# A change to a kernel

A Trainium2 kernel in Tile for eight cores. Each change is traced through the code before it is run; then its result is given, and at the end why.

## The inputs

From the reference program:

~~~python
D_MODEL = 2048
BATCH = 1
SEQ = 256
DEPTH = 2
PLE_DIM = 256
D_A = D_MODEL // 2
A_GROUPS = 8
CONV_A_WIDTH = 31
D_B = D_MODEL // 2
RG_HEADS = 8
RG_HEAD_DIM = D_B // RG_HEADS
CONV_B_WIDTH = 4
RG_C = 8.0
SB_HEADS = 16
SB_HEAD_DIM = D_MODEL // SB_HEADS
BLOCK_Q = 128
D_FF = 4 * D_MODEL
N_EVEN = (DEPTH + 1) // 2
N_ODD = DEPTH // 2
EPS = 1e-6
D_IN_REC = 2 * D_A + 2 * D_B
kernel_name = "hybrid_conformer_rglru_stickbreaking_trunk"
_drawn_inputs = setup_float32
def setup_float32(seed: int = 0) -> dict:
    key = jax.random.key(0)
    ks = jax.random.split(key, 32)
    f32 = jnp.float32
    nrm = lambda k, shape, fan_in: jax.random.normal(k, shape, f32) * (fan_in ** -0.5)
    gain = lambda k, shape: 1.0 + 0.05 * jax.random.normal(k, shape, f32)
    small = lambda k, shape: 0.02 * jax.random.normal(k, shape, f32)
    a_c = jax.random.uniform(ks[16], (N_EVEN, D_B), f32, 0.9, 0.999)
    a0 = a_c ** (1.0 / RG_C)
    rg_lambda = jnp.log(a0) - jnp.log1p(-a0)
    return {
        "x": jax.random.normal(ks[0], (BATCH, SEQ, D_MODEL), f32),
        "p": jax.random.normal(ks[1], (DEPTH, BATCH, SEQ, PLE_DIM), f32),
        "norm_mix_g": gain(ks[2], (DEPTH, D_MODEL)),
        "norm_mlp_g": gain(ks[3], (DEPTH, D_MODEL)),
        "norm_ple_g": gain(ks[4], (DEPTH, D_MODEL)),
        "norm_f_g": gain(ks[5], (D_MODEL,)),
        "w_in_rec": nrm(ks[6], (N_EVEN, D_MODEL, D_IN_REC), D_MODEL),
        "conv_a_w": nrm(ks[7], (N_EVEN, CONV_A_WIDTH, D_A), CONV_A_WIDTH),
        "conv_a_b": small(ks[8], (N_EVEN, D_A)),
        "ln_a_g": gain(ks[9], (N_EVEN, D_A)),
        "ln_a_b": small(ks[10], (N_EVEN, D_A)),
        "conv_b_w": nrm(ks[11], (N_EVEN, CONV_B_WIDTH, D_B), CONV_B_WIDTH),
        "conv_b_b": small(ks[12], (N_EVEN, D_B)),
        "w_rg_a": nrm(ks[13], (N_EVEN, RG_HEADS, RG_HEAD_DIM, RG_HEAD_DIM), RG_HEAD_DIM),
        "b_rg_a": small(ks[14], (N_EVEN, D_B)),
        "w_rg_x": nrm(ks[15], (N_EVEN, RG_HEADS, RG_HEAD_DIM, RG_HEAD_DIM), RG_HEAD_DIM),
        "b_rg_x": small(ks[17], (N_EVEN, D_B)),
        "rg_lambda": rg_lambda,
        "w_out_rec": nrm(ks[18], (N_EVEN, D_A + D_B, D_MODEL), D_A + D_B),
        "w_qkv": nrm(ks[19], (N_ODD, D_MODEL, 3 * D_MODEL), D_MODEL),
        "w_o_attn": nrm(ks[20], (N_ODD, D_MODEL, D_MODEL), D_MODEL),
        "w_mlp_up": nrm(ks[21], (DEPTH, D_MODEL, D_FF), D_MODEL),
        "w_mlp_down": nrm(ks[22], (DEPTH, D_FF, D_MODEL), D_FF),
        "w_ple_proj": nrm(ks[23], (DEPTH, PLE_DIM, D_MODEL), PLE_DIM),
        "w_ple_gate": nrm(ks[24], (DEPTH, D_MODEL, D_MODEL), D_MODEL),
    }
def setup_float32(seed=0):
    import zlib
    import numpy as np
    out = dict(_drawn_inputs(seed))
    spreads = {}
    factors = {'norm_ple_g': 7.326, 'conv_a_b': 3.157, 'ln_a_b': 6.832, 'b_rg_a': 52.824, 'b_rg_x': 29.04}
    for name, (base, spread) in spreads.items():
        noise = np.random.default_rng([zlib.crc32(name.encode()), seed]).standard_normal(out[name].shape)
        drawn = base * np.exp(spread * noise) if base else spread * noise
        out[name] = __import__('jax').numpy.asarray(drawn.astype(out[name].dtype))
    for name, factor in factors.items():
        out[name] = (out[name] * factor).astype(out[name].dtype)
    return out
def setup_inputs():
    return {k: jnp.asarray(v).astype(jnp.bfloat16) for k, v in setup_float32(0).items()}
~~~

## The kernel

This version passes the check below.

~~~python
from concourse import mybir
import concourse.bass as bass
from concourse import masks
ACT = mybir.ActivationFunctionType
ALU = mybir.AluOpType
AX = mybir.AxisListType
BF = mybir.dt.bfloat16
F32 = mybir.dt.float32
C8 = ("core_a", "core_b", "hbm")
G8 = [list(range(8))]
EPS = 1e-6
def input_shard_spec():
    return {
        "x": (None, None, "core_a"),
        "norm_mix_g": (None, "core_a"),
        "w_in_rec": (None, "core_a", ("core_b", "hbm")),
        "norm_mlp_g": (None, C8),
        "norm_ple_g": (None, C8),
        "norm_f_g": (C8,),
        "conv_a_w": (None, None, C8),
        "conv_a_b": (None, C8),
        "ln_a_g": (None, C8),
        "ln_a_b": (None, C8),
        "conv_b_w": (None, None, C8),
        "conv_b_b": (None, C8),
        "w_rg_a": (None, C8, None, None),
        "b_rg_a": (None, C8),
        "w_rg_x": (None, C8, None, None),
        "b_rg_x": (None, C8),
        "rg_lambda": (None, C8),
        "w_out_rec": (None, None, C8),
        "w_o_attn": (None, None, C8),
        "w_mlp_up": (None, None, C8),
        "w_ple_proj": (None, None, C8),
        "w_ple_gate": (None, None, C8),
    }
class K:
    def __init__(self, tc, ins, outs, pools, cc):
        self.tc, self.nc, self.ins, self.outs = tc, tc.nc, ins, outs
        self.p, self.pmm, self.ptp, self.psm, self.pacc = pools
        self.cc = cc
        self.wq = []
        self.gate = None
        self.stream = []
        self.semi = 0
    def t(self, shape, dt, name, tag=None):
        return self.p.tile(shape, dt, name=name, tag=tag or name)
    def ps(self, name, dt=F32, pool=None):
        pool = pool or self.pmm
        n = 512 if dt == F32 else 1024
        return pool.tile([128, n], dt, name=name, tag=pool.name)
    def mm(self, out, lhsT, rhs, first=True, last=True):
        return self.nc.tensor.matmul(out, lhsT=lhsT, rhs=rhs, start=first, stop=last)
    def after(self, d, prev):
        self.tc.add_manual_dep(
            d.ins, prev.ins.name,
            mybir.DependencyInfo(mybir.DependencyClass.Sync, mybir.DependencyReason.DATA),
            reason="weight stream order")
    def wload(self, out, in_, inflight=4):
        d = self.nc.sync.dma_start(out=out, in_=in_)
        if self.gate is not None:
            self.after(d, self.gate)
        if len(self.wq) >= inflight:
            self.after(d, self.wq[-inflight])
        self.wq.append(d)
        return d
    def add(self, name, tag, shape, src, store, pieces=4):
        st = {}
        kk = shape[1] // pieces
        for i in range(pieces):
            def go(i=i):
                if i == 0:
                    st["w"] = self.t(shape, BF, name, tag=tag) if tag is None or isinstance(tag, str) else tag
                    store.append(st["w"])
                a, b = i * kk, (i + 1) * kk
                self.wload(st["w"][:, a:b], src(a, b) if callable(src) else src[:, a:b])
            self.stream.append(go)
    def extra(self, fn):
        self.stream.append(fn)
    def pump(self, n):
        for _ in range(min(n, len(self.stream))):
            self.stream.pop(0)()
    def wload2(self, out, in_, n=4):
        kk = out.shape[1] // n
        for i in range(n):
            self.wload(out[:, i * kk:(i + 1) * kk], in_[:, i * kk:(i + 1) * kk])
    def sem(self):
        s = self.cc.sems[self.semi]
        self.semi += 1
        return s
    def gather(self, dst, src):
        s = self.sem()
        inc = self.cc.remote_dma_broadcast_einops(dst, src, remote_sem=s, repeat="R p f -> S p R f")
        self.cc.wait_inc(s, inc, acquire=[dst])
    def a2a(self, dst, src):
        s = self.sem()
        inc = self.cc.remote_dma_broadcast_einops(dst, src, remote_sem=s, rearrange="R p S f -> S p R f")
        self.cc.wait_inc(s, inc, acquire=[dst])
def kernel(tc, ins, outs):
    nc = tc.nc
    with (
        tc.sbuf_pool(name="sb", bufs=1) as p,
        tc.tile_pool(name="mm", bufs=4, space=bass.MemoryType.PSUM) as pmm,
        tc.tile_pool(name="tp", bufs=1, space=bass.MemoryType.PSUM) as ptp,
        tc.tile_pool(name="sm", bufs=1, space=bass.MemoryType.PSUM) as psm,
        tc.tile_pool(name="acc", bufs=2, space=bass.MemoryType.PSUM) as pacc,
    ):
        def mk(shape, dt, name):
            return p.tile(shape, dt, name=name, tag=name)
        XA = [mk([128, 8, 256], BF, f"xa{h}") for h in range(2)]
        XB = [mk([128, 8, 256], BF, f"xb{h}") for h in range(2)]
        RS = [mk([128, 8, 256], BF, f"rs{h}") for h in range(2)]
        BW = mk([128, 16, 256], BF, "bw")
        WQ = [mk([128, 16, 256], BF, f"wq{i}") for i in range(2)]
        P0 = mk([128, 8, 256], BF, "p0")
        XST = mk([128, 8, 2], F32, "xst")
        LNS = [mk([128, 8, 2], F32, f"lns{h}") for h in range(2)]
        ST = {(n, h): mk([128, 8, 1], F32, f"st{n}{h}") for n in ("h1", "h2", "h3", "h4", "h5", "h6") for h in range(2)}
        shared = [t[:] for t in XA + XB + RS + LNS + WQ + [BW, P0, XST]] + [t[:] for t in ST.values()]
        with tc.collective(replica_groups=G8, shared_outs=shared, sems=44) as cc:
            with tc.manual_schedule():
                body(K(tc, ins, outs, (p, pmm, ptp, psm, pacc), cc), XA, XB, RS, LNS, ST, BW, WQ, P0, XST)
def body(k, XA, XB, RS, LNS, ST, BW, WQ, P0, XST):
    nc, tc, ins = k.nc, k.tc, k.ins
    V, A, P, T = nc.vector, nc.scalar, nc.gpsimd, nc.tensor
    H2 = range(2)
    x = ins["x"]
    xn = k.t([128, 2, 1024], BF, "xn", tag="wqkv2")
    lam = k.t([128, 1], BF, "lam")
    prow0 = k.t([8, 128], BF, "prow0")
    prowA = k.t([35, 128], BF, "prowA")
    k.wload(xn[:, 0, :], x[0, 0:128, :])
    A.dma_start(out=lam[:], in_=ins["rg_lambda"].rearrange("o n -> n o"))
    A.dma_start(out=prow0[:], in_=ins["norm_mix_g"][0, :].rearrange("(r n) -> r n", n=128))
    A.dma_start(out=prowA[0:31, :], in_=ins["conv_a_w"][0])
    k.wload(xn[:, 1, :], x[0, 128:256, :])
    A.dma_start(out=prowA[31:35, :], in_=ins["conv_b_w"][0])
    identb = k.t([128, 128], BF, "identb")
    identf = k.t([128, 128], F32, "identf")
    onesb = k.t([128, 1], BF, "onesb")
    onesc = k.t([128, 1], F32, "onesc")
    onesm = k.t([128, 256], F32, "onesm")
    lneps = k.t([128, 2], F32, "lneps")
    mlow = k.t([128, 128], F32, "mlow")
    mupp = k.t([128, 128], F32, "mupp")
    masks.make_identity(nc, identb[:])
    wcount = [0]
    def warmup(n):
        wcount[0] += 1
        warm = k.ps(f"warm{wcount[0]}", F32, k.psm)
        for _ in range(n):
            k.mm(warm[:, 0:128], identb[:], identb[:])
    warmup(10)
    V.tensor_copy(identf[:], identb[:])
    V.memset(onesb[:], 1.0)
    V.memset(onesc[:], 1.0)
    V.memset(onesm[:], 1.0)
    V.memset(lneps[:, 0:1], 0.0)
    V.memset(lneps[:, 1:2], EPS / 8)
    neghalf = k.t([128, 1], F32, "neghalf")
    negone = k.t([128, 1], F32, "negone")
    V.memset(neghalf[:], -0.5)
    V.memset(negone[:], -1.0)
    yaP = k.t([128, 30 + 256], BF, "yaP")
    xrP = k.t([128, 4 + 256], BF, "xrP")
    V.memset(yaP[:, 0:30], 0.0)
    V.memset(xrP[:, 0:4], 0.0)
    winv = ins["w_in_rec"][0].rearrange("(k q) n -> q k n", q=128)
    win = [k.t([128, 4, 1024], BF, f"win{i}", tag=f"up{i + 2}") for i in H2]
    for kk in range(8):
        k.wload(win[kk // 4][:, kk % 4, :], winv[:, kk, :])
    prowB = k.t([6, 128], BF, "prowB")
    prowG = k.t([10, 128], BF, "prowG")
    xo = k.t([128, 2, 256], BF, "xo")
    pn = k.t([128, 2, 2, 256], BF, "pn", tag="jk")
    wpj = [k.t([128, 2, 256], BF, f"wpj{l}") for l in range(2)]
    wrg = k.t([128, 2, 128], BF, "wrg")
    gfb = k.t([128, 256], BF, "gfb")
    for i, nme in enumerate(["conv_a_b", "ln_a_g", "ln_a_b", "conv_b_b", "b_rg_a", "b_rg_x"]):
        P.dma_start(out=prowB[i:i + 1, :], in_=ins[nme][:, :])
    P.dma_start(out=wrg[:, 0, :], in_=ins["w_rg_a"][0, 0])
    P.dma_start(out=wrg[:, 1, :], in_=ins["w_rg_x"][0, 0])
    def wcol(src, name, store, tag=None):
        k.add(name, tag, [128, 16, 256], src.rearrange("(k q) n -> q k n", q=128), store)
    wout, up, dn, wg, wqkv, wo = [], ([], []), ([], []), [], [], []
    wcol(ins["w_out_rec"][0], "wout", wout, tag=BW)
    k.pump(3)
    pid = nc.sync.partition_id()
    own = (pid % 4) * 256
    def wup(l, store):
        for j in range(4):
            k.add(f"up{l}_{j}", f"up{j}", [128, 16, 256], ins["w_mlp_up"][l].rearrange("(k q) n -> q k n", q=128)[:, :, j * 256:(j + 1) * 256], store)
    def wdown0(store):
        v = ins["w_mlp_down"][0].rearrange("(k q) n -> q k n", q=128)
        for j in range(4):
            k.add(f"dn0_{j}", f"dn{j}", [128, 8, 512], lambda a, b, j=j: v[:, bass.ds(pid * 8 + a, b - a), j * 512:(j + 1) * 512], store)
    def wdown1(store):
        v = ins["w_mlp_down"][1].rearrange("(R u q) n -> q R u n", R=8, q=128)
        for j in range(4):
            k.add(f"dn1_{j}", f"dn{j}", [128, 16, 256], lambda a, b, j=j: v[:, a % 8:a % 8 + b - a, 2 * j + a // 8, bass.ds(pid * 256, 256)], store)
    k.extra(lambda: nc.sync.dma_start(out=prowG[8:10, :], in_=ins["norm_mix_g"][1, bass.ds(own, 256)].rearrange("(c n) -> c n", n=128)))
    k.extra(lambda: nc.sync.dma_start(out=xo[:], in_=x[0, :, bass.ds(own, 256)].rearrange("(h t) n -> t h n", t=128)))
    wup(0, up[0])
    wdown0(dn[0])
    wcol(ins["w_ple_gate"][0], "wg0", wg)
    for l in range(2):
        k.extra(lambda l=l: k.wload(pn[:, l], ins["p"][l, 0].rearrange("(h t) n -> t h n", t=128)))
        k.extra(lambda l=l: k.wload(wpj[l][:], ins["w_ple_proj"][l].rearrange("(k q) n -> q k n", q=128)))
    qkvv = ins["w_qkv"][0].rearrange("(k q) (g n) -> q k g n", q=128, g=3)
    for g in range(3):
        k.add(f"wqkv{g}", WQ[g] if g < 2 else None, [128, 16, 256], qkvv[:, :, g, bass.ds(pid * 256, 256)], wqkv)
    wcol(ins["w_o_attn"][0], "wo", wo)
    wup(1, up[1])
    wdown1(dn[1])
    wcol(ins["w_ple_gate"][1], "wg1", wg, tag=BW)
    c8 = k.t([128, 2], F32, "c8")
    xs = k.t([128, 4], F32, "xs")
    xsp = k.t([128, 2], F32, "xsp")
    rx = k.t([128, 2], F32, "rx")
    junk = k.t([128, 512], BF, "junk", tag="part0")
    junk2 = k.t([128, 512], BF, "junk2", tag="part1")
    A.activation(c8[:, 0:1], lam[:], ACT.Softplus, scale=-1.0)
    def xsq(h):
        A.activation(junk[:, 0:512], xn[:, h, 0:512], ACT.Square, scale=8192 ** -0.5, accum_out=xs[:, 2 * h:2 * h + 1])
    def xstat(h):
        V.scalar_tensor_tensor(junk2[:], xn[:, h, 512:1024], 1.0 / 8192, xn[:, h, 512:1024], op0=ALU.mult, op1=ALU.mult, accum_out=xs[:, 2 * h + 1:2 * h + 2])
    for h in H2:
        xstat(h)
    groups = [(V, 0, 4), (A, 4, 4)]
    pxt = [k.ps(f"pxt{b}", BF, k.pacc) for b in H2]
    def xtrans(h):
        for b, (_, k0, n) in enumerate(groups):
            for i in range(n):
                kk = k0 + i
                T.transpose(pxt[b][:, i * 256 + h * 128:i * 256 + h * 128 + 128], xn[:, h, kk * 128:(kk + 1) * 128], identb[:])
    g0 = k.t([128, 8], F32, "g0")
    parAb = k.t([128, 35], BF, "parAb")
    pt = k.ps("pt0", BF, k.ptp)
    xtrans(0)
    T.transpose(pt[:, 0:8], prow0[:], identb[0:8, 0:8])
    xtrans(1)
    V.tensor_copy(g0[:], pt[:, 0:8])
    dga = k.t([128, 31, 128], BF, "dga", tag="wo")
    dgb = k.t([128, 4, 128], BF, "dgb")
    dgt = k.t([128, 2], BF, "dgt")
    def diags(dst, a, n):
        P.affine_select(out=dst, in_=parAb[:, a:a + n].unsqueeze(2).to_broadcast([128, n, 128]), compare_op=ALU.is_equal, fill=0.0, base=0, pattern=[[0, n], [-1, 128]], channel_multiplier=1)
    xT = k.t([128, 8, 256], BF, "xT", tag="wg0")
    for i in range(4):
        for b, (e, k0, n) in enumerate(groups):
            kk = k0 + i
            src = pxt[b][:, i * 256:(i + 1) * 256]
            if e is V:
                V.tensor_scalar(xT[:, kk, :], src, g0[:, kk:kk + 1], None, op0=ALU.mult)
            else:
                A.activation(xT[:, kk, :], src, ACT.Copy, scale=g0[:, kk:kk + 1])
    xsq(0)
    xsq(1)
    V.tensor_scalar(c8[:, 1:2], c8[:, 0:1], -4.0, None, op0=ALU.mult)
    V.tensor_scalar(c8[:, 0:1], c8[:, 0:1], 4.0, None, op0=ALU.mult)
    A.activation(dgt[:, 1:2], lam[:], ACT.Exp, scale=0.0)
    def bcast(val, name, n=1, pool=None):
        pb = k.ps("pb_" + name, F32, pool or k.psm)
        for i in range(n):
            k.mm(pb[:, i * 128:(i + 1) * 128], val[:, i:i + 1].to_broadcast([128, 128]), identf[:])
        return pb
    pu = [[k.ps(f"pu{h}{c}") for c in range(2)] for h in H2]
    upay = k.t([128, 2, 8, 128], BF, "upay", tag="dn3")
    UR = [RS[h][:].rearrange("p r n -> p (r n)")[:, 0:1024].rearrange("p (r n) -> p r n", r=8) for h in H2]
    def umm(h, kk):
        for c in range(2):
            k.mm(pu[h][c][:], xT[:, kk, h * 128:(h + 1) * 128], win[kk // 4][:, kk % 4, c * 512:(c + 1) * 512], kk == 0, kk == 7)
    def usend(h):
        A.activation(upay[:, h, 4:8, :].rearrange("p s n -> p (s n)"), pu[h][1][:], ACT.Copy, scale=rx[:, h:h + 1])
        k.gate = V.tensor_scalar(upay[:, h, 0:4, :].rearrange("p s n -> p (s n)"), pu[h][0][:], rx[:, h:h + 1], None, op0=ALU.mult)
        s = k.sem()
        inc = k.cc.remote_dma_broadcast_einops(UR[h], upay[:, h], remote_sem=s, rearrange="R p S f -> S p R f")
        k.cc.wait_inc(s, inc, acquire=[UR[h]])
    for h, kk in ((0, 0), (1, 0), (0, 1), (1, 1)):
        umm(h, kk)
    pt2 = k.ps("pt2", BF, k.psm)
    T.transpose(pt2[:, 0:35], prowA[:], identb[0:35, 0:35])
    V.tensor_copy(parAb[:], pt2[:, 0:35])
    for h in H2:
        V.scalar_tensor_tensor(xsp[:, h:h + 1], xs[:, 2 * h:2 * h + 1], EPS / 8, xs[:, 2 * h + 1:2 * h + 2], op0=ALU.add, op1=ALU.add)
    k.gather(XST[:], xsp[:])
    diags(dgb[:], 31, 4)
    diags(dga[:, 0:16], 0, 16)
    V.tensor_reduce(xs[:, 0:2], XST[:].rearrange("p r s -> p s r"), op=ALU.add, axis=AX.X)
    P.tensor_tensor(rx[:], xs[:, 0:2], neghalf[:].to_broadcast([128, 2]), op=ALU.pow)
    diags(dga[:, 16:31], 16, 15)
    for h, kk in ((0, 2), (1, 2), (0, 3), (0, 4), (1, 3), (0, 5), (0, 6), (0, 7)):
        umm(h, kk)
    usend(0)
    k.pump(3)
    parB = k.t([128, 6], F32, "parB")
    parG = k.t([128, 10], F32, "parG")
    parH = k.t([128, 6], F32, "parH")
    pt = k.ps("pt1", BF, k.ptp)
    T.transpose(pt[:, 0:6], prowB[:], identb[0:6, 0:6])
    V.tensor_copy(parB[:], pt[:, 0:6])
    V.tensor_scalar(parH[:], parB[:], 0.5, None, op0=ALU.mult)
    for kk in range(4, 7):
        umm(1, kk)
    def pc(i):
        return parB[:, i:i + 1] if i < 6 else parG[:, i - 6:i - 5]
    ya = [k.t([128, 128], F32, f"ya{h}") for h in H2]
    yq = [k.t([128, 128], BF, f"yq{h}") for h in H2]
    lnp = [k.t([128, 2], F32, f"lnp{h}") for h in H2]
    buf = {n: k.t([128, 256], F32, n, tag=t) for n, t in (("sg", "as0"), ("xcf", "ap0"), ("sA", "am1"), ("sB", "gk1"), ("th", "gk0"), ("gq", "gt1"), ("gr", "gt0"), ("hs", "ap1"), ("rg1", "as1"))}
    rg0 = k.t([128, 256], F32, "rg0", tag="part0")
    xcb = k.t([128, 256], BF, "xcb")
    hc = [slice(0, 128), slice(128, 256)]
    def B(n, h):
        return buf[n][:, hc[h]]
    pra, prr, pcb, pca, pgt = {}, {}, {}, {}, {}
    def recv(h):
        prr[h] = k.ps(f"prr{h}", F32, k.pacc)
        pra[h] = k.ps(f"pra{h}", F32, k.pacc)
        def turned(dst, g):
            for i in range(2):
                k.mm(dst, UR[h][:, g + 4 * i, :], identb[:], i == 0, i == 1)
        turned(prr[h][:, 0:128], 2)
        V.tensor_copy(xrP[:, 4 + h * 128:132 + h * 128], prr[h][:, hc[0]])
        pga = k.ps(f"pga{h}", F32, k.psm)
        turned(pga[:, 0:128], 1)
        A.activation(B("sg", h), pga[:, 0:128], ACT.Tanh, scale=0.5)
        turned(pra[h][:, 0:128], 0)
        turned(pra[h][:, 256:384], 3)
    def gated(h):
        V.scalar_tensor_tensor(yaP[:, 30 + h * 128:158 + h * 128], B("sg", h), 1.0, pra[h][:, 0:128], op0=ALU.add, op1=ALU.mult)
    def conv_b(h):
        pcb[h] = k.ps(f"pcb{h}")
        for i in range(4):
            k.mm(pcb[h][:, 0:128], dgb[:, i, :], xrP[:, h * 128 + i + 1:h * 128 + i + 129], i == 0, i == 3)
        V.tensor_scalar(xcb[:, hc[h]], pcb[h][:, 0:128], pc(3), None, op0=ALU.add)
        A.copy(B("gr", h), pra[h][:, 256:384])
        A.activation(B("xcf", h), pcb[h][:, 0:128], ACT.Identity, scale=0.5, bias=parH[:, 3:4])
    def conv_a(h, a, b):
        if a == 0:
            pca[h] = k.ps(f"pca{h}")
        for i in range(a, b):
            k.mm(pca[h][:, 0:128], dga[:, i, :], yaP[:, h * 128 + i:h * 128 + i + 128], i == 0, i == 30)
    def gates(h, part=None, ps=None):
        if part != 1:
            ps = k.ps(f"pgt{h}")
            for j in range(2):
                k.mm(ps[:, hc[j]], wrg[:, j, :], xcb[:, hc[h]])
        if part == 0:
            return ps
        A.activation(rg0[:, hc[h]], ps[:, hc[0]], ACT.Tanh, scale=0.5, bias=parH[:, 4:5])
        A.activation(B("sA", h), rg0[:, hc[h]], ACT.Exp, scale=c8[:, 1:2], bias=c8[:, 1:2])
        A.activation(B("th", h), rg0[:, hc[h]], ACT.Tanh, scale=c8[:, 0:1], bias=c8[:, 0:1])
        A.activation(B("rg1", h), ps[:, hc[1]], ACT.Tanh, scale=0.5, bias=parH[:, 5:6])
    def gelu_a(h):
        V.scalar_tensor_tensor(B("gq", h), B("gr", h), 0.044715, B("gr", h), op0=ALU.mult, op1=ALU.mult)
        V.scalar_tensor_tensor(B("gq", h), B("gq", h), 1.0, B("gr", h), op0=ALU.add, op1=ALU.mult)
    def gelu_p(h):
        P.tensor_tensor(B("gq", h), B("gr", h), B("gr", h), op=ALU.mult)
        P.tensor_scalar(B("gq", h), B("gq", h), 0.044715, 1.0, op0=ALU.mult, op1=ALU.add)
        P.tensor_tensor(B("gq", h), B("gq", h), B("gr", h), op=ALU.mult)
    def gelu_t(h):
        A.activation(B("gq", h), B("gq", h), ACT.Tanh, scale=0.7978845608028654)
    def lru(h, i):
        if i == 1:
            V.scalar_tensor_tensor(B("xcf", h), B("rg1", h), 1.0, B("xcf", h), op0=ALU.add, op1=ALU.mult)
            return
        V.tensor_tensor(B("sB", h), B("sA", h), B("sA", h), op=ALU.mult)
        V.scalar_tensor_tensor(B("th", h), B("sB", h), 1.0, B("th", h), op0=ALU.add, op1=ALU.mult)
    def root(h):
        A.activation(dgt[:, 1:2], lam[:], ACT.Sqrt, scale=0.0)
        A.activation(B("th", h), B("th", h), ACT.Sqrt)
        A.activation(dgt[:, 0:1], lam[:], ACT.Exp, scale=0.0)
    def scan(h):
        V.tensor_tensor(B("xcf", h), B("xcf", h), B("th", h), op=ALU.mult)
        V.tensor_tensor_scan(B("hs", h), B("sA", h), B("xcf", h), buf["hs"][:, 127:128] if h else 0.0, op0=ALU.mult, op1=ALU.add)
    ypay = [k.t([128, 2, 128], BF, f"ypay{h}", tag=f"pay{h}") for h in H2]
    def ymul(h):
        V.scalar_tensor_tensor(B("gr", h), B("gq", h), 1.0, B("gr", h), op0=ALU.add, op1=ALU.mult)
        V.scalar_tensor_tensor(ypay[h][:, 1, :], B("gr", h), 0.5, B("hs", h), op0=ALU.mult, op1=ALU.mult)
    def conv_ev(h):
        V.tensor_scalar(ya[h][:], pca[h][:, 0:128], 0.5, pc(0), op0=ALU.mult, op1=ALU.add)
        V.tensor_tensor(yq[h][:], ya[h][:], ya[h][:], op=ALU.mult)
    def ln_send(h):
        pl = k.ps(f"pls{h}")
        k.mm(pl[:, 0:1], ya[h][:], onesc[:])
        k.mm(pl[:, 1:2], yq[h][:], onesb[:])
        k.gate = V.scalar_tensor_tensor(lnp[h][:], pl[:, 0:2], 1.0 / 1024, lneps[:], op0=ALU.mult, op1=ALU.add)
        k.gather(LNS[h][:], lnp[h][:])
    s_ = [k.t([128, 2], F32, f"lnr{h}") for h in H2]
    q_ = [k.t([128, 1], F32, f"lnq{h}") for h in H2]
    m_ = [k.t([128, 1], F32, f"lnm{h}") for h in H2]
    z_ = [k.t([128, 128], F32, f"lnz{h}") for h in H2]
    pln = {}
    lnv = [k.t([128, 128], F32, f"lnv{h}", tag=f"hT{h}b") for h in H2]
    def ln_col(h, i, val, pool):
        pln[h, i] = k.ps(f"pln{h}{i}", F32, pool)
        k.mm(pln[h, i][:, 0:128], val.to_broadcast([128, 128]), identf[:])
    def ln_a(h):
        V.tensor_reduce(s_[h][:], LNS[h][:].rearrange("p r s -> p s r"), op=ALU.add, axis=AX.X)
        V.scalar_tensor_tensor(m_[h][:], s_[h][:, 0:1], s_[h][:, 0:1], s_[h][:, 1:2], op0=ALU.mult, op1=ALU.subtract)
        V.tensor_scalar(m_[h][:], m_[h][:], -1.0, EPS, op0=ALU.mult, op1=ALU.max)
        P.tensor_tensor(q_[h][:], m_[h][:], neghalf[:], op=ALU.pow)
        ln_col(h, 0, s_[h][:, 0:1], k.ptp)
    def ln_b(h):
        ln_col(h, 1, q_[h][:, 0:1], k.psm)
    def ln_z(h):
        z = z_[h]
        V.tensor_tensor(z[:], z[:], pln[h, 1][:, 0:128], op=ALU.mult)
        A.activation(B("sg", h), z[:], ACT.Tanh, bias=parH[:, 2:3], scale=parH[:, 1:2])
    def ln_c(h):
        V.tensor_tensor(z_[h][:], ya[h][:], pln[h, 0][:, 0:128], op=ALU.subtract)
    def ln_o(h):
        z, v = z_[h], lnv[h]
        V.tensor_scalar(v[:], z[:], parH[:, 1:2], parH[:, 2:3], op0=ALU.mult, op1=ALU.add)
        k.gate = V.scalar_tensor_tensor(ypay[h][:, 0, :], B("sg", h), 1.0, v[:], op0=ALU.add, op1=ALU.mult)
    def ysend(h):
        k.gather(XA[h][:], ypay[h][:].rearrange("p c t -> p (c t)"))
    umm(1, 7)
    usend(1)
    k.pump(4)
    recv(0)
    gated(0)
    P.dma_start(out=prowG[0:4, :], in_=ins["norm_mlp_g"].rearrange("l (c n) -> (l c) n", n=128))
    P.dma_start(out=prowG[4:8, :], in_=ins["norm_ple_g"].rearrange("l (c n) -> (l c) n", n=128))
    masks.make_lower_triangular(nc, mlow[:], 1.0, diag=False)
    conv_b(0)
    conv_a(0, 0, 10)
    gates(0)
    conv_a(0, 10, 24)
    gelu_a(0)
    gelu_t(0)
    recv(1)
    lru(0, 0)
    conv_a(0, 24, 31)
    conv_ev(0)
    gated(1)
    root(0)
    ln_send(0)
    lru(0, 1)
    conv_b(1)
    k.pump(4)
    conv_a(1, 0, 8)
    ps_g = gates(1, 0)
    scan(0)
    conv_a(1, 8, 22)
    ln_a(0)
    ymul(0)
    ln_c(0)
    gates(1, 1, ps_g)
    gelu_p(1)
    conv_a(1, 22, 31)
    ln_b(0)
    conv_ev(1)
    ln_z(0)
    ln_send(1)
    hT = [k.t([128, 2, 128], F32, f"hT0_{h}", tag=f"hT{h}a") for h in H2]
    pto = k.ps("pto", BF, k.pacc)
    for h in H2:
        for c in range(2):
            T.transpose(pto[:, h * 256 + c * 128:h * 256 + (c + 1) * 128], xo[:, h, c * 128:(c + 1) * 128], identb[:])
    pt = k.ps("pt3", BF, k.pacc)
    T.transpose(pt[:, 0:10], prowG[:], identb[0:10, 0:10])
    ln_o(0)
    ysend(0)
    k.pump(2)
    warmup(16)
    lru(1, 0)
    root(1)
    ln_a(1)
    lru(1, 1)
    ln_c(1)
    V.tensor_copy(parG[:], pt[:, 0:10])
    scan(1)
    V.tensor_copy(hT[0][:].rearrange("p c t -> p (c t)"), pto[:, 0:256])
    gelu_t(1)
    ln_b(1)
    ln_z(1)
    ymul(1)
    ln_o(1)
    ysend(1)
    V.tensor_copy(hT[1][:].rearrange("p c t -> p (c t)"), pto[:, 256:512])
    V.tensor_scalar(mupp[:], mlow[:], -1.0, 1.0, op0=ALU.mult, op1=ALU.add)
    pT = [k.t([128, 2, 256], BF, f"pT{l}") for l in range(2)]
    projT = k.t([128, 2, 256], F32, "projT")
    projK = k.t([128, 2, 256], F32, "projK")
    projG = k.t([128, 2, 256], F32, "projG")
    def p_trans(l):
        pt = k.ps(f"ptp{l}", BF, k.ptp)
        for c in range(2):
            for h in H2:
                T.transpose(pt[:, c * 256 + h * 128:c * 256 + h * 128 + 128], pn[:, l, h, c * 128:(c + 1) * 128], identb[:])
        V.tensor_copy(pT[l][:].rearrange("p c t -> p (c t)"), pt[:, 0:512])
    def p_proj(l):
        ps = k.ps(f"pj{l}")
        for j in range(2):
            for kk in range(2):
                if l == 0:
                    k.mm(ps[:, j * 256:(j + 1) * 256], wpj[0][:, kk, j * 128:(j + 1) * 128], pT[0][:, kk, :], kk == 0, kk == 1)
                else:
                    k.mm(ps[:, j * 256:(j + 1) * 256], pT[1][:, kk, j * 128:(j + 1) * 128], wpj[1][:, kk, :], kk == 0, kk == 1)
        A.copy((projT, projK)[l][:].rearrange("p c t -> p (c t)"), ps[:, 0:512])
    def p_gain():
        for h in H2:
            V.tensor_tensor(projG[:, h, :], projK[:, h, :], gfb[:], op=ALU.mult)
    GM = {"h1": 6, "h2": 10, "h3": 14, "h4": 8, "h5": 12}
    def scaled(h, nm):
        hg = k.t([128, 2, 128], F32, f"hg{nm}{h}", tag=f"hg{h}")
        for c in range(2):
            A.activation(hg[:, c, :], hT[h][:, c, :], ACT.Copy, scale=pc(GM[nm] + c))
        return hg
    def send_c(h, nm, c, delta, dst, hg, st):
        if c == 0:
            st["pay"] = k.t([128, 2, 128], BF, f"pay{nm}{h}", tag=f"pay{h}")
            st["new"] = k.t([128, 2, 128], F32, f"hT{nm}{h}", tag=f"hT{h}" + ("b" if nm in ("h1", "h3", "h5") else "a"))
            st["sq"] = k.t([128, 2, 128], BF, f"sq{nm}{h}", tag=f"sq{h}")
        pay, new, sq = st["pay"], st["new"], st["sq"]
        d = V.scalar_tensor_tensor(pay[:, c, :], delta, pc(GM[nm] + c), hg[:, c, :], op0=ALU.mult, op1=ALU.add)
        if c == 0:
            k.gate = d
        else:
            k.gather(dst[:], pay[:].rearrange("p c t -> p (c t)"))
        V.tensor_tensor(new[:, c, :], delta, hT[h][:, c, :], op=ALU.add)
        d = A.activation(sq[:, c, :], new[:, c, :], ACT.Square)
        if c == 1:
            hT[h] = new
            sqs[h] = sq, d
    def send(h, nm, delta, dst, hg):
        st = {}
        for c in range(2):
            send_c(h, nm, c, delta[c], dst, hg, st)
    sqs = [None, None]
    def stats(h, nm):
        sq, k.gate = sqs[h]
        pl = k.ps(f"pst{nm}{h}", F32, k.psm)
        for c in range(2):
            k.mm(pl[:, 0:1], sq[:, c, :], onesb[:], c == 0, c == 1)
        sp = k.t([128, 1], F32, f"sp{nm}{h}", tag=f"sp{h}")
        V.tensor_scalar(sp[:], pl[:, 0:1], 1.0 / 2048, EPS / 8, op0=ALU.mult, op1=ALU.add)
        k.gather(ST[nm, h][:], sp[:])
    hls = {}
    def tokpow(h, nm, e, name):
        m = k.t([128, 1], F32, f"ms{nm}{h}", tag=f"ms{h}")
        V.tensor_reduce(m[:], ST[nm, h][:].rearrange("p r s -> p (r s)"), op=ALU.add, axis=AX.X)
        r = k.t([128, 1], F32, f"{name}{nm}{h}", tag=f"{name}{h}")
        P.tensor_tensor(r[:], m[:], (neghalf if e == -0.5 else negone)[:], op=ALU.pow)
        hl = k.t([128, 2], BF, f"{name}hl{nm}{h}", tag=f"{name}hl{h}")
        P.tensor_copy(hl[:, 0:1], r[:])
        P.tensor_tensor(hl[:, 1:2], r[:], hl[:, 0:1], op=ALU.subtract)
        hls[h, nm] = hl
        return r
    def rstd_of(h, nm):
        return tokpow(h, nm, -0.5, "rstd")
    def bc_sb(val, h, nm):
        pb = k.ps("pb_" + nm + str(h), F32, k.psm)
        for i in range(2):
            k.mm(pb[:, 0:128], hls[h, nm][:, i:i + 1].to_broadcast([128, 128]), identb[:], i == 0, i == 1)
        b = k.t([128, 128], F32, f"bc{nm}{h}", tag=f"bc{h}")
        A.copy(b[:], pb[:, 0:128])
        return b
    def bc3(b, n):
        return b[:].unsqueeze(1).to_broadcast([128, n, 128])
    def colmm(h, w, X, name, mid=None):
        ps = [k.ps(f"{name}{c}") for c in range(2)]
        for c in range(2):
            for kk in range(16):
                k.mm(ps[c][:, 0:128], w[:, kk, c * 128:(c + 1) * 128], X(kk), kk == 0, kk == 15)
                if mid and c == 1 and kk == 7:
                    mid()
        return [q[:, 0:128] for q in ps]
    def xk(buf, h):
        return lambda kk: buf[h][:, kk // 2, (kk % 2) * 128:(kk % 2) * 128 + 128]
    def xy(buf, h):
        return lambda kk: buf[h][:, kk % 8, (kk // 8) * 128:(kk // 8) * 128 + 128]
    hid = {}
    def upu(l, h, u, mid=None):
        X = xk(XB, h)
        if (l, h) not in hid:
            hid[l, h] = k.t([128, 8, 128], BF, f"hid{l}{h}", tag=f"hid{h}")
        j, m = divmod(u, 2)
        ps = k.ps(f"pup{l}{h}{u}")
        for kk in range(16):
            k.mm(ps[:, 0:128], up[l][j][:, kk, m * 128:(m + 1) * 128], X(kk), kk == 0, kk == 15)
            if kk == 7 and mid:
                mid()
        r = k.t([128, 128], F32, f"rel{l}{h}{u}", tag=f"rel{u % 2}")
        A.activation(r[:], ps[:, 0:128], ACT.Relu)
        V.tensor_tensor(hid[l, h][:, u, :], r[:], r[:], op=ALU.mult)
    part = {}
    evac = {}
    prev = {}
    def dnu(l, h, u, mid=None):
        if (l, h) not in part:
            part[l, h] = P0[:].rearrange("p r n -> p (r n)").rearrange("p (m t) -> p m t", m=16) if h == 0 else k.t([128, 16, 128], BF, f"part{l}{h}", tag=f"part{h}")
        j, o = u // 2, (u % 2) * 2
        w = lambda m, kk: dn[l][j][:, kk, (o + m) * 128:(o + m + 1) * 128]
        if u == 0:
            pss = [k.ps(f"pdn{l}{h}{u}{m}") for m in range(2)]
            for m, kk in [(0, i) for i in range(7)] + [(1, i) for i in range(7)] + [(0, 7), (1, 7)]:
                k.mm(pss[m][:, 0:128], w(m, kk), hid[l, h][:, kk, :], kk == 0, kk == 7)
            for m in range(2):
                V.tensor_tensor(part[l, h][:, m, :], pss[m][:, 0:128], inv[h][:], op=ALU.mult)
            return
        ps = k.ps(f"pdn{l}{h}{u}")
        for m in range(2):
            for kk in range(8):
                k.mm(ps[:, m * 128:(m + 1) * 128], w(m, kk), hid[l, h][:, kk, :], kk == 0, kk == 7)
            if m == 0 and mid:
                mid()
        prev[l, h] = evac.get((l, h))
        evac[l, h] = V.tensor_tensor(part[l, h][:, 2 * u:2 * u + 2, :], ps[:, 0:256].rearrange("p (m t) -> p m t", m=2), bc3(inv[h], 2), op=ALU.mult)
    HG = [[BW[:, 0:8, :], BW[:, 8:16, :], RS[0][:, :, :], P0[:, :, :]],
          [WQ[i][:, c * 8:(c + 1) * 8, :] for i in range(2) for c in range(2)]]
    acc = {}
    def hsend(h, j):
        k.gather(HG[h][j], hid[1, h][:, 2 * j:2 * j + 2, :].rearrange("p u t -> p (u t)"))
    def dcol(h, j, c):
        if (h, c) not in acc:
            acc[h, c] = k.ps(f"pD{h}{c}", F32, k.pacc)
        for i in range(16):
            R, u = i % 8, i // 8
            k.mm(acc[h, c][:, 0:128], dn[1][j][:, i, c * 128:(c + 1) * 128], HG[h][j][:, R, u * 128:(u + 1) * 128], j == 0 and i == 0, j == 3 and i == 15)
        if j == 3:
            t = k.t([128, 128], F32, f"dl{h}{c}", tag=f"lnz{c}")
            V.tensor_tensor(t[:], acc[h, c][:, 0:128], inv[h][:], op=ALU.mult)
            if c == 0:
                acc[h] = {}
            send_c(h, "h5", c, t[:], XA[h], hg5[h], acc[h])
    hg5 = {}
    def rs_send(l, h):
        k.gate = prev[l, h]
        k.a2a(RS[h][:], part[l, h][:, :, :].rearrange("p (r c) t -> p r (c t)", r=8))
    def rs_sum(l, h):
        ps = [k.ps(f"prs{l}{h}{c}") for c in range(2)]
        for c in range(2):
            for r in range(8):
                k.mm(ps[c][:, 0:128], identb[:], RS[h][:, r, c * 128:(c + 1) * 128], r == 0, r == 7)
        return [q[:, 0:128] for q in ps]
    vals = {}
    def prep(h, nm, e=-0.5):
        vals[h, nm] = tokpow(h, nm, e, "rstd" if e == -0.5 else "inv")
    def stage_B(h):
        hg = scaled(h, "h1")
        ps = colmm(h, wout[0], xy(XA, h), f"pB{h}")
        send(h, "h1", ps, XB[h], hg)
    inv = {}
    def invb(h, nm):
        inv[h] = bc_sb(vals[h, nm], h, nm)
    def after_mlp(l, h, nm):
        hg = scaled(h, nm)
        ps = rs_sum(l, h)
        send(h, nm, ps, XA[h], hg)
    rbs = {}
    def rb(h, nm):
        r = vals[h, nm]
        rbs[h, nm] = (r, bc_sb(r, h, nm))
    def stage_gate0(h):
        hg = scaled(h, "h3")
        prep(h, "h2")
        ps = colmm(h, wg[0], xk(XA, h), f"pE{h}", mid=lambda: rb(h, "h2"))
        t = k.t([128, 2, 128], F32, f"gt{h}")
        b = rbs[h, "h2"][1]
        for c in range(2):
            V.tensor_tensor(t[:, c, :], ps[c], b[:], op=ALU.mult)
            A.activation(t[:, c, :], t[:, c, :], ACT.Sigmoid)
        for c in range(2):
            V.tensor_tensor(t[:, c, :], t[:, c, :], projT[:, c, h * 128:(h + 1) * 128], op=ALU.mult)
        send(h, "h3", [t[:, 0, :], t[:, 1, :]], XB[h], hg)
    qT = [k.t([128, 2, 128], BF, f"qT{h}") for h in H2]
    kT = k.t([128, 2, 256], BF, "kT")
    vv = [k.t([128, 256], BF, f"vv{h}") for h in H2]
    def stage_q(h):
        prep(h, "h3")
        psq = colmm(h, wqkv[0], xk(XB, h), f"pq{h}")
        rb(h, "h3")
        for c in range(2):
            V.tensor_tensor(qT[h][:, c, :], psq[c], rbs[h, "h3"][1][:], op=ALU.mult)
    def stage_k(h):
        psk = colmm(h, wqkv[1], xk(XB, h), f"pk{h}")
        for c in range(2):
            V.tensor_tensor(kT[:, c, h * 128:(h + 1) * 128], psk[c], rbs[h, "h3"][1][:], op=ALU.mult)
    pvs = {}
    def stage_v(h, a, b):
        X = xk(XB, h)
        if a == 0:
            pvs[h] = k.ps(f"pv{h}")
        for kk in range(a, b):
            k.mm(pvs[h][:, 0:256], X(kk), wqkv[2][:, kk, :], kk == 0, kk == 15)
        if b == 16:
            A.activation(vv[h][:], pvs[h][:, 0:256], ACT.Copy, scale=rbs[h, "h3"][0][:])
    att = {}
    def attn_scores(h):
        nk = (h + 1) * 128
        ps = k.ps(f"pz{h}")
        for c in range(2):
            k.mm(ps[:, c * nk:(c + 1) * nk], qT[h][:, c, :], kT[:, c, 0:nk])
        s = k.t([128, 2, nk], F32, f"as{h}")
        m = k.t([128, 2, nk], F32, f"am{h}")
        sc = 1.0 / 128 ** 0.5
        z = ps[:, 0:2 * nk]
        A.activation(m[:].rearrange("p c n -> p (c n)"), z, ACT.Sigmoid, scale=-sc)
        A.activation(s[:].rearrange("p c n -> p (c n)"), z, ACT.Sigmoid, scale=sc)
        d = slice(nk - 128, nk)
        V.tensor_tensor(m[:, :, d], m[:, :, d], bc3(mupp, 2), op=ALU.max)
        V.tensor_tensor(s[:, :, d], s[:, :, d], bc3(mlow, 2), op=ALU.mult)
        pr = k.t([128, 2, nk], F32, f"ap{h}")
        V.memset(pr[:, :, nk - 1:nk], 1.0)
        for c in range(2):
            V.tensor_tensor_scan(pr[:, c, 0:nk - 1][:, ::-1], m[:, c, 1:nk][:, ::-1], onesm[:, 0:nk - 1], 1.0, op0=ALU.mult, op1=ALU.mult)
        w = k.t([128, 2, nk], BF, f"aw{h}")
        V.tensor_tensor(w[:], s[:], pr[:], op=ALU.mult)
        att[h] = w
    def attn_wt(h):
        w = att[h]
        nb = h + 1
        pt = k.ps(f"pwt{h}", BF, k.ptp)
        for c in range(2):
            for b in range(nb):
                o = (c * nb + b) * 128
                T.transpose(pt[:, o:o + 128], w[:, c, b * 128:(b + 1) * 128], identb[:])
        wT = k.t([128, 2 * nb, 128], BF, f"wT{h}")
        k.gate = A.copy(wT[:].rearrange("p b t -> p (b t)"), pt[:, 0:2 * nb * 128])
        att[h] = wT
    def attn_out(h):
        wT = att[h]
        nb = h + 1
        po = k.ps(f"po{h}")
        for c in range(2):
            for b in range(nb):
                k.mm(po[:, c * 128:(c + 1) * 128], vv[b][:, c * 128:(c + 1) * 128], wT[:, c * nb + b, :], b == 0, b == nb - 1)
        pay = k.t([128, 2, 128], BF, f"opay{h}", tag=f"pay{h}")
        V.tensor_copy(pay[:].rearrange("p c t -> p (c t)"), po[:, 0:256])
        k.gather(XA[h][:], pay[:].rearrange("p c t -> p (c t)"))
    def stage_wo(h):
        hg = scaled(h, "h4")
        ps = colmm(h, wo[0], xk(XA, h), f"pH{h}")
        send(h, "h4", ps, XB[h], hg)
    h5 = [None, None]
    h5g = [None, None]
    def turn(h):
        pt = k.ps(f"ph5{h}", F32, k.ptp)
        for c in range(2):
            T.transpose(pt[:, c * 128:(c + 1) * 128], hT[h][:, c, :], identf[:])
        h5[h] = k.t([128, 256], F32, f"h5{h}")
        A.copy(h5[h][:], pt[:, 0:256])
        h5g[h] = k.t([128, 256], F32, f"h5g{h}")
        V.tensor_tensor(h5g[h][:], h5[h][:], gfb[:], op=ALU.mult)
    def stage_gate1(h):
        X = xk(XA, h)
        s = k.t([128, 256], F32, f"gk{h}")
        u = k.t([128, 256], F32, f"as{h}_k", tag=f"as{h}")
        pay = k.t([128, 256], BF, f"fpay{h}", tag=f"pay{h}")
        sp = k.t([128, 3], F32, f"sp6{h}")
        jk = k.t([128, 256], BF, f"jk{h}", tag="jk")
        prep(h, "h5")
        r = vals[h, "h5"]
        def tail(c):
            cs = slice(c * 128, (c + 1) * 128)
            V.tensor_tensor(s[:, cs], s[:, cs], projK[:, h, cs], op=ALU.mult)
            V.tensor_tensor(s[:, cs], s[:, cs], h5[h][:, cs], op=ALU.add)
        for c in range(2):
            cs = slice(c * 128, (c + 1) * 128)
            ps = k.ps(f"pK{h}{c}")
            for kk in range(16):
                k.mm(ps[:, 0:128], X(kk), wg[1][:, kk, cs], kk == 0, kk == 15)
            A.activation(s[:, cs], ps[:, 0:128], ACT.Sigmoid, scale=r[:])
            V.tensor_tensor(u[:, cs], s[:, cs], projG[:, h, cs], op=ALU.mult)
            V.tensor_tensor(pay[:, cs], u[:, cs], h5g[h][:, cs], op=ALU.add)
            if c == 0:
                tail(0)
        k.gather(XB[h][:], pay[:])
        tail(1)
        return h, s, sp, jk
    def gate1_stats(h, s, sp, jk):
        for c in range(2):
            cs = slice(c * 128, (c + 1) * 128)
            A.activation(jk[:, cs], s[:, cs], ACT.Square, scale=2048 ** -0.5, accum_out=sp[:, c:c + 1])
        V.scalar_tensor_tensor(sp[:, 2:3], sp[:, 0:1], EPS / 8, sp[:, 1:2], op0=ALU.add, op1=ALU.add)
        k.gather(ST["h6", h][:], sp[:, 2:3])
    def finish(h):
        r = rstd_of(h, "h6")
        o = P0[:].rearrange("p r n -> p (r n)") if h == 0 else k.t([128, 2048], BF, f"o{h}", tag=f"part{h}")
        for c in range(4):
            cs = slice(c * 512, (c + 1) * 512)
            V.tensor_scalar(o[:, cs], XB[h][:, c * 2:(c + 1) * 2, :].rearrange("p r n -> p (r n)"), r[:], None, op0=ALU.mult)
            (A if c % 2 else nc.sync).dma_start(out=k.outs[0][0, h * 128:(h + 1) * 128, cs], in_=o[:, cs])
    def U(l, h, *us, mid=None):
        for i, u in enumerate(us):
            upu(l, h, u, mid if i == len(us) - 1 else None)
    def D(l, h, *us, mid=None):
        for i, u in enumerate(us):
            dnu(l, h, u, mid if i == len(us) - 1 else None)
    def st(h, nm):
        return lambda: stats(h, nm)
    stage_B(0)
    k.pump(2)
    warmup(12)
    stage_B(1)
    k.pump(27)
    A.activation(dgt[:, 1:2], lam[:], ACT.Sigmoid)
    U(0, 0, 0, mid=st(0, "h1"))
    U(0, 0, 1, 2, mid=st(1, "h1"))
    U(0, 0, 3)
    prep(0, "h1", -1.0)
    U(0, 0, 4)
    prep(1, "h1", -1.0)
    U(0, 0, 5)
    invb(0, "h1")
    U(0, 0, 6)
    invb(1, "h1")
    U(0, 0, 7)
    D(0, 0, 0, 1)
    U(0, 1, 0)
    D(0, 0, 2, 3)
    U(0, 1, 1)
    D(0, 0, 4, 5)
    U(0, 1, 2)
    D(0, 0, 6, 7)
    rs_send(0, 0)
    P.dma_start(out=gfb[:], in_=ins["norm_f_g"].rearrange("(o n) -> o n", o=1).to_broadcast([128, 256]))
    k.pump(4)
    U(0, 1, 3, 4, 5)
    after_mlp(0, 0, "h2")
    p_trans(0)
    U(0, 1, 6, 7, mid=st(0, "h2"))
    k.pump(8)
    p_proj(0)
    D(0, 1, 0)
    stage_gate0(0)
    D(0, 1, 1, 2)
    stats(0, "h3")
    k.pump(12)
    D(0, 1, 3)
    stage_q(0)
    stage_k(0)
    stage_v(0, 0, 4)
    attn_scores(0)
    stage_v(0, 4, 16)
    D(0, 1, 4)
    attn_wt(0)
    D(0, 1, 5)
    attn_out(0)
    k.pump(1)
    D(0, 1, 6, 7)
    rs_send(0, 1)
    k.pump(1)
    p_trans(1)
    warmup(6)
    p_proj(1)
    stage_wo(0)
    after_mlp(0, 1, "h2")
    warmup(8)
    stats(0, "h4")
    warmup(8)
    stats(1, "h2")
    k.pump(7)
    U(1, 0, 0, 1)
    hsend(0, 0)
    stage_gate0(1)
    prep(0, "h4", -1.0)
    U(1, 0, 2, 3)
    stats(1, "h3")
    hsend(0, 1)
    k.pump(10)
    U(1, 0, 4)
    p_gain()
    stage_q(1)
    stage_k(1)
    stage_v(1, 0, 4)
    attn_scores(1)
    stage_v(1, 4, 16)
    U(1, 0, 5)
    hsend(0, 2)
    U(1, 0, 6)
    attn_wt(1)
    U(1, 0, 7)
    attn_out(1)
    hsend(0, 3)
    k.pump(2)
    dcol(0, 0, 0)
    dcol(0, 0, 1)
    dcol(0, 1, 0)
    stage_wo(1)
    dcol(0, 1, 1)
    dcol(0, 2, 0)
    stats(1, "h4")
    k.pump(100)
    dcol(0, 2, 1)
    invb(0, "h4")
    hg5[0] = scaled(0, "h5")
    U(1, 1, 0, 1)
    hsend(1, 0)
    U(1, 1, 2, 3)
    hsend(1, 1)
    prep(1, "h4", -1.0)
    dcol(0, 3, 0)
    dcol(0, 3, 1)
    U(1, 1, 4, 5)
    hsend(1, 2)
    stats(0, "h5")
    turn(0)
    invb(1, "h4")
    U(1, 1, 6, 7)
    hsend(1, 3)
    g1 = stage_gate1(0)
    hg5[1] = scaled(1, "h5")
    dcol(1, 0, 0)
    gate1_stats(*g1)
    dcol(1, 0, 1)
    dcol(1, 1, 0)
    dcol(1, 1, 1)
    finish(0)
    dcol(1, 2, 0)
    dcol(1, 2, 1)
    dcol(1, 3, 0)
    dcol(1, 3, 1)
    warmup(10)
    stats(1, "h5")
    turn(1)
    warmup(14)
    g1 = stage_gate1(1)
    gate1_stats(*g1)
    finish(1)
~~~

## The check

Each version is built for the chip and then run in the instruction-level simulator with its race detector on. The run must end, and the outputs must be finite and agree with the reference within bounds. A version can fail by a data race, a semaphore race, a deadlock, NaN or inf, wrong values, a read of memory that it has not written, or a refusal by the build. The simulator fills memory that was never written with NaN and refuses most reads of bytes that still belong to an earlier tile. Tile gives a tile its slot at its first write; tiles of one tag take their slots in the order in which the code first writes them, while other ready work may be reordered; a deadlock over slots is found when the kernel is built. The race detector takes semaphore waits and drains, with what follows from them, as order. Queue order serves between TensorE's matmuls and transposes, except in the row-tile case below; on another engine it does not order a compute instruction's write after an earlier compute instruction's read, whatever the distance. It also counts as data races, when nothing orders them, two engines on one PSUM bank and 32-partition quadrant, reads included; two matmuls from different row tiles of one tiling mode into one bank and quadrant; and two Pool instructions in which different Q7 cores both read or both write the same 16 partitions, the cores being counted from each operand's start partition. A wait on an engine's compute instruction covers its earlier compute instructions. Most reads of SBUF or PSUM bytes last written under another tensor's name are refused, padding included.

## Change 1, to the kernel above

~~~diff
--- before.py
+++ after.py
@@ -823,7 +823,7 @@
     after_mlp(0, 0, "h2")
     p_trans(0)
     U(0, 1, 6, 7, mid=st(0, "h2"))
-    k.pump(8)
+    k.pump(6)
     p_proj(0)
     D(0, 1, 0)
     stage_gate0(0)
@@ -843,25 +843,24 @@
     k.pump(1)
     D(0, 1, 6, 7)
     rs_send(0, 1)
-    k.pump(1)
     p_trans(1)
     warmup(6)
+    stage_wo(0)
+    k.pump(1)
+    after_mlp(0, 1, "h2")
     p_proj(1)
-    stage_wo(0)
-    after_mlp(0, 1, "h2")
-    warmup(8)
     stats(0, "h4")
-    warmup(8)
-    stats(1, "h2")
-    k.pump(7)
-    U(1, 0, 0, 1)
+    warmup(12)
+    U(1, 0, 0, mid=st(1, "h2"))
+    k.pump(6)
+    U(1, 0, 1)
     hsend(0, 0)
     stage_gate0(1)
     prep(0, "h4", -1.0)
     U(1, 0, 2, 3)
     stats(1, "h3")
     hsend(0, 1)
-    k.pump(10)
+    k.pump(8)
     U(1, 0, 4)
     p_gain()
     stage_q(1)
@@ -876,7 +875,7 @@
     U(1, 0, 7)
     attn_out(1)
     hsend(0, 3)
-    k.pump(2)
+    k.pump(4)
     dcol(0, 0, 0)
     dcol(0, 0, 1)
     dcol(0, 1, 0)
@@ -895,11 +894,12 @@
     prep(1, "h4", -1.0)
     dcol(0, 3, 0)
     dcol(0, 3, 1)
-    U(1, 1, 4, 5)
+    U(1, 1, 4)
+    invb(1, "h4")
+    U(1, 1, 5)
     hsend(1, 2)
     stats(0, "h5")
     turn(0)
-    invb(1, "h4")
     U(1, 1, 6, 7)
     hsend(1, 3)
     g1 = stage_gate1(0)
~~~

### Trace

1. Hunks in order.
 - Hunk 1: `k.pump(8)` becomes `k.pump(6)`, so the weight stream lags by two pieces.
 - Hunk 2a: the pump(1) after `rs_send(0, 1)` goes. `stage_wo(0)` moves ahead of a new `k.pump(1)`, and `p_proj(1)` moves after `after_mlp(0, 1, "h2")`. Touches pools `mm` and `ptp`, tags `pay0`/`hg0`/`hT0*`, XB[0] and `projK`.
 - Hunk 2b: two `warmup(8)` become one `warmup(12)`, and `stats(1, "h2")` becomes the `mid` of `U(1, 0, 0, ...)`. Touches pool `sm` and a gather semaphore.
 - Hunk 2c: `pump(7)` becomes `pump(6)`, placed after `U(1,0,0)`; `pump(10)` becomes 8.
 - Hunk 3: `pump(2)` becomes `pump(4)` before the first `dcol`.
 - Hunk 4: `invb(1, "h4")` moves between `U(1,1,4)` and `U(1,1,5)`. Touches tag `bc1` and pool `sm`.

2. Stream numbering, from the `add`/`extra` calls in order. wout 0-3; prowG 4; xo 5; up0 (4 tiles × 4 pieces) 6-21; dn0 22-37; wg0 38-41; pn0, wpj0, pn1, wpj1 42-45; wqkv0 46-49, wqkv1 50-53, wqkv2 54-57; wo 58-61; up1_0 62-65, up1_1 66-69, up1_2 70-73, up1_3 74-77; dn1_0 78-81, dn1_1 82-85, dn1_2 86-89, dn1_3 90-93; wg1 94-97. The total is 98.

3. Pumps common to both versions: 3 (after wout), 3 (after `usend(0)`), 4 (after `usend(1)`), 4 (after `conv_b(1)`), 2 (after `ysend(0)`), 2 (after `stage_B(0)`), 27, and 4 after `rs_send(0, 0)`. The sum is 49.
 Before: 49, 57, 69, 70, 71, 78, 88, 90, then the rest. The count 90 ends exactly at piece 89, the last of dn1_2, which agrees with the numbering.
 After: 49, 55, 67, 68, 69, 75, 83, 87, then the rest. The net change before `pump(100)` is -2 -1 -2 +2 = -3.

4. Does hunk 1 starve anything near it? `p_proj(0)` reads wpj0 (43) and pT0, from pn0 (42); 55 pieces are issued. `stage_gate0(0)` reads wg0 (38-41). `stage_q(0)`, `stage_k(0)` and `stage_v(0)` read wqkv up to 57, after the pump(12) that brings the count to 67. All are written in the code before their reads.

5. Does hunk 2a starve `stage_wo(0)`? It reads `wo[0]`, pieces 58-61, with 68 issued. `p_trans(1)` reads pn1 (44) and `p_proj(1)` reads wpj1 (45). The only reader of `projK` before `tail` is `p_gain()`, which stays later. The moved calls keep h=0 data (`pay0`, `hT[0]`, XB[0]) apart from h=1 data (`pay1`, `hT[1]`, XA[1]). `stage_wo(0)` needs XA[0] from `attn_out(0)`, already issued; its `hT[0]` is h3's. Nothing here waits on a later instruction.

6. Does the statistics move lose a producer? `stats(1, "h2")` reads `sqs[1]`, set by `send` inside `after_mlp(0, 1, "h2")`, which is earlier. The `mid` fires at kk == 7 while `pup100` is open in an `mm` bank; `pst` is in pool `sm`, another bank, so its start flag clears no bits of the open group. The Trainium skill's PSUM page says that clearing covers only the bank that holds the output. Semaphores are still taken in the order h4/0 then h2/1.

7. up1 tiles, read by read. `U(1,0,0)`: up1_0 (62-65), 69 issued. `U(1,0,1)`: the same tile. `U(1,0,2,3)`: up1_1 (66-69), 75 issued. `U(1,0,4)` and `U(1,0,5)`: up1_2 (70-73), 83 issued. `U(1,0,6)` and `U(1,0,7)`: up1_3 (74-77), 83 issued. Every piece precedes its reader.

8. dn1 tiles, at hunk 3. After `k.pump(4)` the count is 87, so pieces 0 to 86 are issued. `dcol(0, 0, 0)` and `dcol(0, 0, 1)` read dn1_0 (78-81): present. `dcol(0, 1, 0)` and `dcol(0, 1, 1)` read dn1_1 (82-85): present.
 `dcol(0, 2, 0)` reads `dn[1][2]`, pieces 86-89. Is there another pump before it? The order is `dcol(0, 1, 0)`, `stage_wo(1)`, `dcol(0, 1, 1)`, `dcol(0, 2, 0)`, `stats(1, "h4")`, `k.pump(100)`. None lies between.

9. What has been written at that point? In `add`, shape [128, 16, 256] with 4 pieces gives kk = 4. Piece 86 has i = 0: it creates the tile, appends it to the store, and loads `st["w"][:, 0:4]`. The list lookup `dn[1][2]` therefore succeeds. Rows 4:8, 8:12 and 12:16 are pieces 87, 88 and 89, issued only in `k.pump(100)`.
 The matmul loop is `for i in range(16)` with `dn[1][j][:, i, c * 128:(c + 1) * 128]`. Trips i = 0..3 read loaded rows. Trip i = 4 reads row 4, bytes 2048-2559 of each partition's 8192, which no instruction has written under the name dn1_2. The last trip, i = 15, reads row 15, equally unwritten.

10. Could the dependency tracker make that matmul wait for the later load? It records reads after writes from accesses already traced; a load traced afterwards becomes a write after this read and waits for the matmul. So the read comes first on every schedule.
 The slot is tag `dn2`, last held by dn0_2 ([128, 8, 512], the same 8192 bytes). Its bytes remain there under another tile's name, and the check refuses such a read rather than returning stale values.

11. Hunk 4: `invb(1, "h4")` needs `vals[1, "h4"]` and `hls`, from `prep(1, "h4", -1.0)` some lines above. Its old `bc1` tile served `stage_k(1)` and earlier, all issued before. `inv[1]` is first needed in `dcol(1, 3, 0)`. Nothing breaks. The later reads `dcol(0, 2, 1)`, dn1_3 and wg1 follow `pump(100)`.

12. Weighing: one fault, certain on all schedules. Three quarters of dn1_2 is read by `dcol(0, 2, 0)` before its loads are issued, because the pump counts sum to 87 where 90 are needed. No earlier read, slot wait or bank was found to fail. The forecast is a refused read of bytes that still belong to dn0_2, ahead of any comparison of values.

Verdict before the run: it reads memory that it has not written, or goes out of bounds (chance of passing: 3 in 100).

### Result

The version read memory that it had not written, or went out of bounds.

~~~text
concourse.bass_interp.WorkerFailure: Worker process crashed during simulation: 1 (exit code 1), 2 (exit code 1), 3 (exit code 1), 4 (exit code 1), 6 (exit code 1), 7 (exit code 1), 8 (exit code 1)
Worker 1 raised RuntimeError: Attempt to read data for sbuf tensor dn1_2_2231 (id: 235) accessed memory that's potentially conflicting with
- dn0_2_740 (line 47, id: 128)
~~~

## Trying a fix

Steps 8 to 10 found it. Worker 1's message has dn1_2_2231 (id 235) read over bytes of dn0_2_740 (id 128). The count is 87 at `dcol(0, 2, 0)`, while pieces 87 to 89 still wait for `k.pump(100)`. Three more must be issued, and the change's last pump before `dcol(0, 0, 0)` can supply them.

~~~diff
--- before.py
+++ after.py
@@ -876,5 +876,5 @@
     attn_out(1)
     hsend(0, 3)
-    k.pump(4)
+    k.pump(7)
     dcol(0, 0, 0)
     dcol(0, 0, 1)
~~~

Seven pieces raise the count from 83 to 90, so 83 to 89 complete dn1_1 and dn1_2 before their first `dcol`. The slot `dn2` had its last reader in `D(0, 1, 5)`, and the gate is the copy in `attn_wt(1)`, so both waits look backwards. Pieces 90 to 97, with the rewrite of BW by wg1, stay in `k.pump(100)`. What remains is a fault in the moved statistics or `invb(1, "h4")` that the refusal hid; none was found by reading. Chance of passing: 91 in 100.

The patched version passed the check.

The pass confirms the count: `k.pump(7)` reaches 90 before the first `dcol`, so the patch cures the fault. The refusal is gone, and no fault in the moved statistics or `invb(1, "h4")` showed, though no run tested those hunks alone; the patched version was not run on a chip. It gives up part of the stream's lag: the three pieces are issued at this pump. By reading, `k.pump(8)`, the previous pump, could carry them too; that was not run.

## Why change 1 failed

Code order decides: a load traced after a read becomes a write after that read, so nothing makes the matmul wait for it. By the check's rule, most reads of bytes that still belong to an earlier tile are refused, this matmul's among them. Before the change the pumps reached 88 and then, ahead of the first `dcol`, 90, the last piece of dn1_2.

A chip would be harmed too (not run): by the code's order the matmul takes layer 0's leftover weights in rows 4 to 15.

The trace in hindsight. The forecast was right. Three details are wrong and change nothing. With c = 0, trip i = 4 in step 9 reads only columns 0:128 of row 4, bytes 2048-2303, and so step 12's "Three quarters of dn1_2" should be three eighths. Step 1 lists pool `ptp`, which none of the calls moved in hunk 2a uses. Steps 8 and 9 decided it. Step 10 named the earlier owner, and the message confirms it. The result also settles that a later-issued load gave this read no protection, and the pass of the patched version, which differs only in the pump count, bears out the recount of steps 2 and 3.

To carry over. When a change moves or resizes calls that release a queued weight stream, or moves a consumer of it, add up the running total at each consumer and compare it with the index of the last piece that the consumer reads; a tile whose first piece alone is issued already looks present in the code.
